# A change to a kernel

A Trainium2 kernel in raw Bass. Each change is traced through the code before it is run; then its result is given, and at the end why.

## The inputs

From the reference program:

~~~python
D_MODEL = 1024
BATCH = 1
SEQ = 512
DEPTH = 2
HEAD_DIM = 64
N_MIXERS = 4
MIX_W = D_MODEL // N_MIXERS
HEADS_PER_MIXER = MIX_W // HEAD_DIM
N_MIX_HEADS = N_MIXERS * HEADS_PER_MIXER
N_IN_PIECES = 11
IN_COLS = N_IN_PIECES * MIX_W
BLOCK = 128
SGU_CHUNK = 128
DILATED_PATTERNS = ((128, 1), (512, 4), (2048, 16))
CONV_WIDTH = 3
PEER_HEADS = 8
PEER_N_KEYS = 128
PEER_N_EXPERTS = PEER_N_KEYS * PEER_N_KEYS
PEER_HALF = 128
PEER_QUERY_DIM = 2 * PEER_HALF
PEER_TOPK = 16
PEER_TOKEN_CHUNK = 128
RMS_EPS = 1e-6
NEG = -1e30
kernel_name = "hybrid_sgu_dilated_conv_stickbreak_peer"
_drawn_inputs = setup_inputs
def setup_inputs(seed: int = 0) -> dict:
    key = jax.random.key(seed)
    ks = jax.random.split(key, 20)
    f32 = jnp.float32
    nrm = lambda k, shape, s: jax.random.normal(k, shape, f32) * s
    gain = lambda k, shape: 1.0 + 0.02 * jax.random.normal(k, shape, f32)
    return {
        "x": jax.random.normal(ks[0], (BATCH, SEQ, D_MODEL), f32),
        "g_mix_norm": gain(ks[1], (DEPTH, D_MODEL)),
        "w_in": nrm(ks[2], (DEPTH, D_MODEL, IN_COLS), D_MODEL ** -0.5),
        "w_sgu": nrm(ks[3], (DEPTH, HEADS_PER_MIXER, SGU_CHUNK, SGU_CHUNK), SGU_CHUNK ** -0.5),
        "b_sgu": gain(ks[4], (DEPTH, HEADS_PER_MIXER, SGU_CHUNK)),
        "g_sgu_v": gain(ks[5], (DEPTH, MIX_W)),
        "g_q_dil": gain(ks[6], (DEPTH, HEAD_DIM)),
        "g_k_dil": gain(ks[7], (DEPTH, HEAD_DIM)),
        "conv_w": nrm(ks[8], (DEPTH, CONV_WIDTH, MIX_W), CONV_WIDTH ** -0.5),
        "g_q_sb": gain(ks[9], (DEPTH, HEAD_DIM)),
        "g_k_sb": gain(ks[10], (DEPTH, HEAD_DIM)),
        "g_head_out": gain(ks[11], (DEPTH, D_MODEL)),
        "w_out": nrm(ks[12], (DEPTH, D_MODEL, D_MODEL), D_MODEL ** -0.5),
        "g_ffn_norm": gain(ks[13], (DEPTH, D_MODEL)),
        "w_peer_q": nrm(ks[14], (DEPTH, D_MODEL, PEER_HEADS * PEER_QUERY_DIM), D_MODEL ** -0.5),
        "peer_sub_keys": nrm(ks[15], (DEPTH, PEER_HEADS, 2, PEER_N_KEYS, PEER_HALF), PEER_HALF ** -0.5),
        "peer_u": nrm(ks[16], (DEPTH, PEER_N_EXPERTS, D_MODEL), D_MODEL ** -0.5),
        "peer_v": nrm(ks[17], (DEPTH, PEER_N_EXPERTS, D_MODEL), PEER_HEADS ** -0.5),
    }
def setup_inputs(seed=0):
    import zlib
    import numpy as np
    out = dict(_drawn_inputs(seed))
    spreads = {}
    factors = {'b_sgu': 4.161,
     'g_sgu_v': 3.565,
     'g_q_dil': 2.987,
     'g_k_dil': 2.895,
     'g_q_sb': 3.794,
     'g_k_sb': 3.767}
    for name, (base, spread) in spreads.items():
        noise = np.random.default_rng([zlib.crc32(name.encode()), seed]).standard_normal(out[name].shape)
        drawn = base * np.exp(spread * noise) if base else spread * noise
        out[name] = __import__('jax').numpy.asarray(drawn.astype(out[name].dtype))
    for name, factor in factors.items():
        out[name] = (out[name] * factor).astype(out[name].dtype)
    return out
~~~

## The kernel

This version passes the check below. Parts that the changes do not touch are left out, as marked.

~~~python
from contextlib import ExitStack
import numpy as np
import concourse.bass as bass
from concourse import mybir
F32 = mybir.dt.float32
U32 = mybir.dt.uint32
I32 = mybir.dt.int32
ALU = mybir.AluOpType
ACT = mybir.ActivationFunctionType
AX = mybir.AxisListType
P = 128
D = 1024
SEQ = 512
DEPTH = 2
NC = SEQ // P
STEPS = DEPTH * NC
KD = D // P
H, HD = 4, 64
MW = H * HD
PW = 256
N_IN, N_OUT, N_Q = 11, D // PW, 8
PIECES = N_IN + N_OUT + N_Q
PH, TOPK = 8, 16
SLOTS = PH * TOPK
HEADS = STEPS * PH
EPS = 1e-6
NEG = -1e30
FAR = 1e33
SLOPES = [2.0 ** (-8.0 * (h + 1) / H) for h in range(H)]
LOWEST = -3.0e38
ROOT_MAGIC = 0x5F3759DF
NEWTON = 4
IN_ORDER = [2, 3, 8, 9, 4, 10, 0, 1, 5, 6, 7]
DV, BV, SU, SV, CB = 4, 5, 6, 7, 8
NB = 12
W_EARLY = 12
NW = 2
ND = 4
NS = 3
GROUPS = [((0,), -90, 1.0, 1.0), ((1,), 22, 0.85, 1.05), ((2, 3), 131, 0.64, 1.2), ((4, 5), 336, 0.9, 1.3),
          ((6, 7), 594, 0.9, 1.5)]
GROUP_OF = {s: steps for steps, *_ in GROUPS for s in steps}
def mixer_parts(s, at):
    p = [("act", at + t, part, 0) for t, part in
         ((10, "v squares"), (19, "conv taken"), (46, "cat squares"), (49, "catT"))]
    p += [("pe", at + t, part, 0) for t, part in ((18, "conv"), (21, "sgu"), (44, "stick out"), (48, "catT"))]
    p += [("dve", at + t, part, 0) for t, part in
          ((11, "sgu in"), (15, "conv"), (19.5, "dil out"), (22, "sgu"), (45, "stick out"), (47, "cat"))]
    for h in range(H):
        o = at + 4 * h
        p += [("pe", o, "scores", h), ("dve", o + 1, "bias", h), ("act", o + 2, "dil exp", h),
              ("dve", o + 3, "weigh", h), ("pe", o + 4, "dil T", h), ("act", o + 5, "dil taken", h),
              ("pe", o + 6, "dil out", h)]
    for i in range(s % NC + 1):
        o = at + 20 + 6 * i
        p += [("pe", o, "logits", i), ("act", o + 1, "logits", i), ("dve", o + 2, "softplus", i),
              ("pe", o + 3, "sums", i), ("dve", o + 4, "exponent", i), ("act", o + 5, "stick exp", i)]
    return p
def top_parts(at):
    return [("pe", at, "key scores"), ("act", at + 0.5, "key scores"), ("dve", at + 1, "top keys"),
            ("dve", at + 2, "top pairs"), ("act", at + 3, "gate exp"), ("dve", at + 4, "gate")]
def front_parts(steps):
    p, a, n = [], steps[0], len(steps)
    def add(parts, s):
        p.extend((eng, t, part, s, i) for eng, t, part, i in parts)
    for j, s in enumerate(steps):
        o = 4 * j
        add([("act", o, "norm1", 0), ("dve", o + 1, "norm1", 0), ("pe", o + 2, "hT1", 0), ("act", o + 3, "hT1", 0)], s)
    start = 4 * n
    for i in range(N_IN):
        o = start + 2 * n * i
        add([("pe", o, "piece", i), ("act", o + n, "piece", i)], a)
    for j, s in enumerate(steps):
        o = start + 8 * n + 6 * j
        add([("act", o, "qk squares", 0), ("dve", o + 1, "qk", 0), ("pe", o + 3, "qk", 0), ("act", o + 4, "qk taken", 0)], s)
    mix = 18 if n == 1 else 50
    for j, s in enumerate(steps):
        add(mixer_parts(s, mix + 50 * j), s)
    out = mix + 50 * n
    for i in range(N_OUT):
        add([("pe", out + 1.5 * n * i, "piece", N_IN + i), ("dve", out + 1.5 * n * i + n, "out", i)], a)
    second = out + 6 * n - 1
    for j, s in enumerate(steps):
        o = second + 4 * j
        add([("act", o, "norm2", 0), ("dve", o + 1, "norm2", 0), ("pe", o + 2, "hT2", 0), ("act", o + 3, "hT2", 0)], s)
    top = second + 4 * n
    for h in range(PH):
        o = top + (5 * n - n // 2) * h
        add([("pe", o, "piece", N_IN + N_OUT + h), ("act", o + n, "queries", h)], a)
        for j, s in enumerate(steps):
            p.extend((eng, t, part, s, h) for eng, t, part in top_parts(o + n + 1 + 4 * j))
    return p, top
def part_tables():
    tables = {"act": [], "pe": [], "dve": []}
    for steps, start, rate, top_rate in GROUPS:
        parts, top = front_parts(steps)
        for eng, t, part, s, i in parts:
            tables[eng].append((start + rate * min(t, top) + top_rate * max(t - top, 0), part, s, i))
    return {eng: sorted(rows, key=lambda row: row[0]) for eng, rows in tables.items()}
PARTS = part_tables()
FIRST_SLOT = int(min(row[0] for rows in PARTS.values() for row in rows)) - 1
def at_slot(eng, slot):
    return [row[1:] for row in PARTS[eng] if slot <= row[0] < slot + 1]
def numbers(eng, *names):
    rows = [row[1:] for row in PARTS[eng] if row[1] in names]
    return {row: n for n, row in enumerate(rows)}
PIECE_NO = {(s, i): n for (_, s, i), n in numbers("pe", "piece").items()}
PIECE_LIST = list(PIECE_NO)
TOP_NO = {(s, h): n for (_, s, h), n in numbers("dve", "top pairs").items()}
QUERY_NO = {(s, h): n for (_, s, h), n in numbers("act", "queries").items()}
NORM_NO = {(part, s): n for (part, s, _), n in numbers("dve", "norm1", "qk", "sgu in", "cat", "norm2").items()}
NORMED_NO = {(part, s): n for (part, s, _), n in numbers("dve", "norm1", "cat", "norm2").items()}
PSO_NO = {key: n for n, key in enumerate(
    k for k in numbers("pe", "dil out", "sgu", "sums", "stick out") if k[0] != "dil out" or k[2] == 0)}
PSS_LIST = list(numbers("pe", "scores", "logits", "key scores"))
HN_LIST = [(part, s) for part, s, _ in numbers("dve", "norm1", "qk", "sgu in", "cat", "norm2")]
BATCH_NO, _batches = {}, 0
for _part, _s, _i in numbers("pe", "hT1", "qk", "dil T", "conv", "catT", "hT2"):
    BATCH_NO[_part, _s, _i] = _batches
    _batches += 1 if _part in ("dil T", "conv") else 2
def vector_rows(J):
    return BUSY_ROWS.get(J, (3, 7, 11, 15))
BUSY_ROWS = {J: (1, 3, 5, 7, 9, 11, 13, 15) for J in range(8, 15)}
BUSY_ROWS.update({J: (7, 15) for lo, hi in ((15, 20), (30, 36), (46, 53)) for J in range(lo, hi)})
V_NO, _counts = {}, [0, 0]
for _J in range(HEADS):
    for _k in range(TOPK):
        _by = int(_k in vector_rows(_J))
        V_NO[_J, _k] = _by, _counts[_by]
        _counts[_by] += 1
def v_rows(J, by):
    return sum(V_NO[K, k][0] == by for K in range(J) for k in range(TOPK))
C_ID, C_TRI, C_ONE, C_DELTA = 0, P, 2 * P, 3 * P
C_MULT = C_DELTA + SEQ
C_STRICT = C_MULT + SEQ
C_NEG = C_STRICT + P
C_TRIL = C_NEG + P
C_IOTA = C_TRIL + P
C_WIDTH = C_IOTA + TOPK
# ... lines 140 to 147 left out
        + ((delta >= 0) & (delta % 16 == 0))
    c[:, C_DELTA:C_DELTA + SEQ] = np.where(mult > 0, delta, FAR)
    c[:, C_MULT:C_MULT + SEQ] = mult
    c[:, C_STRICT:C_STRICT + P] = row < col
    c[:, C_NEG:C_NEG + P] = np.where(row < col, 0.0, NEG)
    c[:, C_TRIL:C_TRIL + P] = row <= col
    c[:, C_IOTA:C_IOTA + TOPK] = np.arange(TOPK)
    return c
def gather_plan():
    plan = []
    for J in range(HEADS + 1):
        for k in range(TOPK):
            if J < HEADS:
                plan.append(("u", J, k))
            if J >= 1:
                plan.append(("v", J - 1, k))
    return plan
def trunk(nc, x_in, cst_in, w_in, w_out, w_q, subkeys, w_sgu, b_sgu, conv_w, g_mix, g_head, g_ffn,
          g_sgu, g_qd, g_kd, g_qs, g_ks, *rest):
    tables_u, tables_v, out = rest[:DEPTH], rest[DEPTH:2 * DEPTH], rest[2 * DEPTH]
    plan = gather_plan()
    at = {g: q for q, g in enumerate(plan)}
    with ExitStack() as ctx:
        def sb(name, shape, dt=F32):
            return ctx.enter_context(nc.sbuf_tensor(name, shape, dt))
        def ps(name, shape):
            return ctx.enter_context(nc.psum_tensor(name, shape, F32))
        def sem(name):
            return ctx.enter_context(nc.semaphore(name))
        x = sb("x", [P, NC, D])
        ring = sb("ring", [P, NB, D])
        wr = sb("wr", [P, NW, KD, PW])
        cst = sb("cst", [P, C_WIDTH])
        gain_f = sb("gain_f", [P, D])
        gain_t = sb("gain_t", [P, 2, KD])
        g64 = sb("g64", [P, 4, HD])
        gsv = sb("gsv", [P, MW])
        sgw = sb("sgw", [P, H, P])
        sgb = sb("sgb", [P, H])
        cvw = sb("cvw", [P, 2, 3])
        sub = sb("sub", [P, 2 * PH, P])
        hn = sb("hn", [P, D])
        hT = sb("hT", [P, KD, 2 * P])
        htok = sb("htok", [P, NS, D])
        tm = sb("tm", [P, 2, 6, MW])
        fm = sb("fm", [P, 3, 2, 2, P])
        vd = sb("vd", [P, NC, MW])
        vs = sb("vs", [P, NC, MW])
        kdT = sb("kdT", [P, 2, SEQ])
        ksT = sb("ksT", [P, 2, SEQ])
        qdT = sb("qdT", [P, 2, 2, P])
        qsT = sb("qsT", [P, 2, 2, P])
        sq = hn
        cat = sb("cat", [P, 4, MW])
        prob = sb("prob", [P, 2, SEQ])
        probT = sb("probT", [P, 2, SEQ])
        zs, soft = prob, probT
        later = sb("later", [P, SEQ])
        stick = sb("stick", [P, NC, SEQ])
        yc = sb("yc", [P, 2, P + 2])
        cv = sb("cv", [P, 2, P])
        ss = sb("ss", [P, 16])
        rs = sb("rs", [P, 16])
        nt = sb("nt", [P, 2, 16])
        nmax = sb("nmax", [P, H])
        den = sb("den", [P, H])
        rden = sb("rden", [P, H])
        qT = sb("qT", [P, 2, 2, 2 * P])
        sc = sb("sc", [P, 2, 2, P])
        sc2 = sb("sc2", [P, 2 * P])
        sv = sb("sv", [P, 2, TOPK])
        si = sb("si", [P, 2, TOPK], U32)
        cand = sb("cand", [P, TOPK, TOPK])
        top = sb("top", [P, TOPK])
        pos = sb("pos", [P, 3, TOPK], U32)
        hot = sb("hot", [P, 2, TOPK, TOPK])
        pick = sb("pick", [P, 2, TOPK])
        idx = sb("idx", [P, NS, SLOTS], I32)
        gate = sb("gate", [P, NS, SLOTS])
        gsum = sb("gsum", [P, 1])
        rsum = sb("rsum", [P, 1])
        adot = sb("adot", [P, SLOTS])
        gl = sb("gl", [P, TOPK])
        wgt = sb("wgt", [P, 2, TOPK])
        diag = sb("diag", [P, ND, P])
        psY = ps("psY", [P, D])
        psP = ps("psP", [P, 2, 512])
        psT = ps("psT", [P, 2, 512])
        psS = ps("psS", [P, 512])
        psO = ps("psO", [P, 512])
        ident = cst[:, C_ID:C_ID + P]
        one = cst[:, C_ONE:C_ONE + 1]
        s_cst = sem("s_cst")
        s_x = [sem(f"s_x{c}") for c in range(NC)]
        s_par = sem("params_loaded")
        s_late = sem("late_params_loaded")
        w_landed = [sem(f"w_landed{i}") for i in range(NW)]
        we_landed = [sem(f"we_landed{i}") for i in range(NB // 2)]
        g_landed = [sem(f"g_landed{i}") for i in range(NB)]
        piece_used = sem("piece_used")
        piece_ready = sem("piece_ready")
        psp_act = sem("psp_act")
        psp_dve = sem("psp_dve")
        tp_ready = sem("tp_ready")
        tp_taken = sem("tp_taken")
        sumsq = sem("sumsq")
        normed = sem("normed")
        qk_done = sem("qk_done")
        scored = sem("scored")
        biased = sem("biased")
        expd = sem("expd")
        weighed = sem("weighed")
        dil_out = sem("dil_out")
        z_half = sem("z_half")
        z_ready = sem("z_ready")
        z_taken = sem("z_taken")
        softed = sem("softed")
        sum_ready = sem("sum_ready")
        lesser = sem("lesser")
        sticked = sem("sticked")
        sb_out = sem("sb_out")
        pso_free = sem("pso_free")
        sgu_in = sem("sgu_in")
        sgu_out = sem("sgu_out")
        conv_done = sem("conv_done")
        cat_sq = sem("cat_sq")
        x_mixed = sem("x_mixed")
        s_scores = sem("s_scores")
        s_taken = sem("s_taken")
        top_exp = sem("top_exp")
        idx_ready = sem("idx_ready")
        gate_ready = sem("gate_ready")
        qk_squared = sem("qk_squared")
        v_squared = sem("v_squared")
        cat_squared = sem("cat_squared")
        dotted = sem("dotted")
        a_gelu = sem("a_gelu")
        w_ready = sem("w_ready")
        diag_ready = sem("diag_ready")
        v_used = sem("v_used")
        vx_used = sem("vx_used")
        x_done = sem("x_done")
        s_out = sem("s_out")
        dve_chain, act_chain = sem("dve_chain"), sem("act_chain")
        def uses_before(s):
            return sum(t % NC + 1 for t in range(s))
        def piece_at(G):
            if G < W_EARLY:
                n = NB // 2
                return (ring[:, 2 * (G % n):2 * (G % n) + 2].rearrange("p a (k w) -> p (a k) w", w=PW),
                        we_landed[G % n], 16 * (G // n + 1), G - n + 1)
            return wr[:, G % NW], w_landed[G % NW], 16 * ((G - W_EARLY) // NW + 1), G - NW + 1 if G >= W_EARLY + NW else 0
        def psp_sem(i):
            return psp_dve if N_IN <= i < N_IN + N_OUT else psp_act
        def psp_freed(G):
            freed = psp_sem(PIECE_LIST[G][1])
            return freed, sum(psp_sem(i) is freed for _, i in PIECE_LIST[:G + 1])
        def hn_free(part, s):
            n = HN_LIST.index((part, s))
            if n == 0:
                return None
            part, s = HN_LIST[n - 1]
            if part == "sgu in":
                return sumsq, NORM_NO["sgu in", s] + 1
            return tp_ready, BATCH_NO[{"norm1": "hT1", "qk": "qk", "cat": "catT", "norm2": "hT2"}[part], s, 0] + 2
        def pss_free(part, s, i):
            n = PSS_LIST.index((part, s, i))
            if n == 0:
                return None
            part, s, i = PSS_LIST[n - 1]
            return {"scores": (biased, H * s + i + 1), "logits": (z_taken, uses_before(s) + i + 1),
                    "key scores": (s_taken, TOP_NO.get((s, i), 0) + 1)}[part]
        def wait_for(eng, what):
            if what is not None:
                eng.wait_ge(*what)
        block = ctx.enter_context(nc.Block())
        @block.sync
        def _(sp):
            def parameters(l):
                for dst, src in ((gain_t[:, 0], g_mix), (gain_t[:, 1], g_head), (sgb, b_sgu), (cvw, conv_w)):
                    sp.dma_start(dst[:], src[l]).then_inc(s_par, 16)
                for dst, g in ((g64[:, 0], g_qd), (g64[:, 1], g_kd), (g64[:, 2], g_qs), (g64[:, 3], g_ks), (gsv, g_sgu)):
                    sp.dma_start(dst[:], g[l].partition_broadcast(P)).then_inc(s_par, 16)
            def late_parameters(l):
                sp.dma_start(sgw[:], w_sgu[l]).then_inc(s_late, 16)
                sp.dma_start(gain_f[:], g_ffn[l].partition_broadcast(P)).then_inc(s_late, 16)
                sp.dma_start(sub[:], subkeys[l]).then_inc(s_late, 16)
            sp.dma_start(x[:, 0], x_in[0:P]).then_inc(s_x[0], 16)
            sp.dma_start(cst[:], cst_in).then_inc(s_cst, 16)
            parameters(0)
            for G, (s, i) in enumerate(PIECE_LIST):
                l = s // NC
                if (s, i) == (NC, 0):
                    sp.wait_ge(idx_ready, PH * s)
                    parameters(l)
                    late_parameters(l)
                if G == NB // 2:
                    late_parameters(0)
                    for c in range(1, NC):
                        sp.dma_start(x[:, c], x_in[c * P:(c + 1) * P]).then_inc(s_x[c], 16)
                place, there, _, used = piece_at(G)
                if used > 0:
                    sp.wait_ge(piece_used, used)
                src = w_in[l, i] if i < N_IN else w_out[l, i - N_IN] if i < N_IN + N_OUT else w_q[l, i - N_IN - N_OUT]
                sp.dma_start(place, src).then_inc(there, 16)
            for c in range(NC):
                sp.wait_ge(x_done, STEPS - NC + c + 1)
                sp.dma_start(out[c * P:(c + 1) * P], x[:, c]).then_inc(s_out, 16)
            sp.wait_ge(s_out, 16 * NC)
        N_PAR, N_LATE = 9 * 16, 3 * 16
        @block.gpsimd
        def _(pool):
            for q, (kind, J, k) in enumerate(plan):
                s, h = divmod(J, PH)
                if kind == "u" and k == 0:
                    pool.wait_ge(idx_ready, TOP_NO[s, h] + 1)
                    if J == 0:
                        pool.wait_ge(piece_used, W_EARLY)
                if q >= NB:
                    k0, J0, i0 = plan[q - NB]
                    if k0 == "u":
                        pool.wait_ge(dotted, TOPK * J0 + i0 + 1)
                    else:
                        by, m = V_NO[J0, i0]
                        pool.wait_ge(vx_used if by else v_used, m + 1)
                table = (tables_u if kind == "u" else tables_v)[s // NC]
                n = h * TOPK + k
                pool.indirect_dma_start(out=ring[:, q % NB], out_offset=None, in_=table,
                                        in_offset=bass.IndirectOffsetOnAxis(ap=idx[:, s % NS, n:n + 1], axis=0)
                                        ).then_inc(g_landed[q % NB], 16)
        def landed(eng, g):
            q = at[g]
            eng.wait_ge(g_landed[q % NB], 16 * (q // NB + 1))
        @block.scalar
        def _(act):
            made = [0]
            def link(ins):
                made[0] += 1
                ins.then_inc(act_chain, 1)
                act.wait_ge(act_chain, made[0])
            def take_batch(b, dst, width=512):
                act.wait_ge(tp_ready, b + 1)
                nc.scalar.activation(dst, psT[:, b % 2, :width], ACT.Copy).then_inc(tp_taken, 1)
            def row_sumsq(s):
                l, c = divmod(s, NC)
                link(nc.scalar.activation(sq[:], x[:, c], ACT.Square, accum_out=ss[:, 0:1]))
                act.sem_inc(sumsq, 1)
            def take_hT(part, s, first, gain):
                j, G = GROUP_OF[s].index(s), PIECE_NO[GROUP_OF[s][0], first]
                o = slice(j * P, (j + 1) * P)
                if G:
                    act.wait_ge(piece_used, G)
                for b in range(2):
                    n = BATCH_NO[part, s, 0] + b
                    act.wait_ge(tp_ready, n + 1)
                    if gain is None:
                        last = nc.scalar.activation(hT[:, 4 * b:4 * b + 4, o],
                                                    psT[:, n % 2].rearrange("p (k t) -> p k t", t=P), ACT.Copy)
                    else:
                        for k in range(4):
                            last = nc.scalar.activation(hT[:, 4 * b + k, o], psT[:, n % 2, k * P:(k + 1) * P], ACT.Copy,
                                                        scale=gain_t[:, gain, 4 * b + k:4 * b + k + 1])
                    last.then_inc(tp_taken, 1)
            def front(s, part, i):
                l, c = divmod(s, NC)
                j = GROUP_OF[s].index(s)
                if part == "norm1":
                    if s == 0:
                        act.wait_ge(s_cst, 16)
                    if c == 0:
                        act.wait_ge(s_par, N_PAR * (l + 1))
                    act.wait_ge(s_x[c], 16)
                    if l:
                        act.wait_ge(x_done, s - NC + 1)
                    wait_for(act, hn_free("norm1", s))
                    row_sumsq(s)
                elif part == "hT1":
                    take_hT("hT1", s, 0, 0)
                elif part == "piece":
                    G, n = PIECE_NO[s, i], len(GROUP_OF[s])
                    act.wait_ge(piece_ready, G + 1)
                    if i == 0 and s:
                        act.wait_ge(cat_sq, s)
                    src = psP[:, G % 2, :n * PW].rearrange("p (j w) -> p j w", j=n)
                    if i < 4:
                        dst = tm[:, :n, i]
                    elif i in (DV, BV):
                        dst = (vd if i == DV else vs)[:, c:c + n]
                        if l:
                            act.wait_ge(sb_out, NC * l)
                    elif i in (SU, SV):
                        dst = tm[:, :n, 4 + i - SU]
                    else:
                        src = psP[:, G % 2, :n * PW].rearrange("p (b j t) -> p b j t", b=2, j=n)
                        dst = fm[:, i - CB, :, :n]
                    nc.scalar.activation(dst, src, ACT.Gelu_apprx_tanh if i in (SU, SV) else ACT.Copy).then_inc(psp_act, 1)
                elif part == "qk squares":
                    wait_for(act, hn_free("qk", s))
                    act.wait_ge(*psp_freed(PIECE_NO[GROUP_OF[s][0], 3]))
                    nc.scalar.activation(sq[:], tm[:, j, 0:4].rearrange("p a b -> p (a b)"), ACT.Square).then_inc(qk_squared, 1)
                elif part == "qk taken":
                    for m, (dq, dk) in enumerate(((qdT, kdT), (qsT, ksT))):
                        n = BATCH_NO["qk", s, 0] + m
                        act.wait_ge(tp_ready, n + 1)
                        v = psT[:, n % 2].rearrange("p (a b) -> p a b", a=4)
                        nc.scalar.activation(dq[:, j], v[:, 0:2], ACT.Copy)
                        nc.scalar.activation(dk[:, :, c * P:(c + 1) * P], v[:, 2:4], ACT.Copy).then_inc(tp_taken, 1)
                elif part == "v squares":
                    wait_for(act, hn_free("sgu in", s))
                    act.wait_ge(*psp_freed(PIECE_NO[GROUP_OF[s][0], SV]))
                    nc.scalar.activation(sq[:, :MW], tm[:, j, 5], ACT.Square).then_inc(v_squared, 1)
                elif part == "dil exp":
                    w = (c + 1) * P
                    act.wait_ge(biased, H * s + i + 1)
                    nc.scalar.activation(prob[:, i % 2, :w], prob[:, i % 2, :w], ACT.Exp,
                                         bias=nmax[:, i:i + 1]).then_inc(expd, 1)
                elif part == "dil taken":
                    w = (c + 1) * P
                    if i >= 2:
                        act.wait_ge(dil_out, H * s + i - 1)
                    elif s:
                        act.wait_ge(sticked, uses_before(s))
                        act.wait_ge(sum_ready, uses_before(s))
                    take_batch(BATCH_NO["dil T", s, i], probT[:, i % 2, :w], w)
                elif part == "logits":
                    if i > c:
                        return
                    u = uses_before(s) + i
                    act.wait_ge(z_ready, u + 1)
                    if i == 0:
                        act.wait_ge(dil_out, H * (s + 1))
                    if i >= 2:
                        act.wait_ge(sticked, u - 1)
                        act.wait_ge(softed, u)
                        act.wait_ge(sum_ready, u - 1)
                    link(nc.scalar.activation(soft[:, u % 2], psS[:], ACT.Abs))
                    nc.scalar.activation(zs[:, u % 2], psS[:], ACT.Copy)
                    link(nc.scalar.activation(soft[:, u % 2], soft[:, u % 2], ACT.Exp, scale=-1.0))
                    nc.scalar.activation(soft[:, u % 2], soft[:, u % 2], ACT.Ln, bias=one).then_inc(z_taken, 1)
                elif part == "stick exp":
                    if i > c:
                        return
                    u = uses_before(s) + i
                    act.wait_ge(lesser, u + 1)
                    if s:
                        act.wait_ge(sb_out, s)
                    nc.scalar.activation(stick[:, c - i], zs[:, u % 2], ACT.Exp).then_inc(sticked, 1)
                elif part == "conv taken":
                    if s:
                        act.wait_ge(normed, NORMED_NO["cat", s - 1] + 1)
                    take_batch(BATCH_NO["conv", s, 0], cat[:, 2], MW)
                elif part == "cat squares":
                    act.wait_ge(cat_sq, s + 1)
                    wait_for(act, hn_free("cat", s))
                    nc.scalar.activation(sq[:], cat[:].rearrange("p a b -> p (a b)"), ACT.Square).then_inc(cat_squared, 1)
                elif part == "catT":
                    take_hT("catT", s, N_IN, 1)
                elif part == "norm2":
                    wait_for(act, hn_free("norm2", s))
                    act.wait_ge(x_mixed, s + 1)
                    row_sumsq(s)
                elif part == "hT2":
                    take_hT("hT2", s, N_IN + N_OUT, None)
                elif part == "queries":
                    G, n, Q = PIECE_NO[s, N_IN + N_OUT + i], len(GROUP_OF[s]), QUERY_NO[s, i]
                    act.wait_ge(piece_ready, G + 1)
                    if Q >= 2:
                        s0, h0 = list(QUERY_NO)[Q - 2]
                        act.wait_ge(s_scores, TOP_NO[GROUP_OF[s0][-1], h0] + 1)
                    nc.scalar.activation(qT[:, Q % 2, :, :n * P], psP[:, G % 2, :n * PW].rearrange("p (b t) -> p b t", b=2),
                                         ACT.Copy).then_inc(psp_act, 1)
                elif part == "key scores":
                    T = TOP_NO[s, i]
                    if T >= 2:
                        act.wait_ge(idx_ready, T - 1)
                    act.wait_ge(s_scores, T + 1)
                    nc.scalar.activation(sc[:, T % 2].rearrange("p a b -> p (a b)"), psS[:, :2 * P],
                                         ACT.Copy).then_inc(s_taken, 1)
                elif part == "gate exp":
                    T = TOP_NO[s, i]
                    act.wait_ge(idx_ready, T + 1)
                    if T:
                        act.wait_ge(gate_ready, T)
                    g = gate[:, s % NS, i * TOPK:(i + 1) * TOPK]
                    nc.scalar.activation(g, g, ACT.Exp, accum_out=gsum[:]).then_inc(top_exp, 1)
            for slot in range(FIRST_SLOT, 0):
                for part, s, i in at_slot("act", slot):
                    front(s, part, i)
            for J in range(HEADS + 1):
                for k in range(TOPK):
                    by, m = V_NO.get((J - 1, k), (1, 0))
                    if by == 0:
                        act.wait_ge(w_ready, J)
                        if m >= ND:
                            act.wait_ge(v_used, m - ND + 1)
                        nc.scalar.activation(diag[:, m % ND], ident, ACT.Copy,
                                             scale=wgt[:, (J - 1) % 2, k:k + 1]).then_inc(diag_ready, 1)
                    for part, s, i in at_slot("act", J * TOPK + k):
                        front(s, part, i)
                if J < HEADS:
                    act.wait_ge(dotted, TOPK * (J + 1))
                    if J:
                        act.wait_ge(w_ready, J)
                    nc.scalar.activation(gl[:], adot[:, J % PH * TOPK:(J % PH + 1) * TOPK],
                                         ACT.Gelu_apprx_tanh).then_inc(a_gelu, 1)
        @block.tensor
        def _(pe):
            def transposes(b, srcs):
                if b >= 2:
                    pe.wait_ge(tp_taken, b - 1)
                for i, src in enumerate(srcs):
                    last = nc.tensor.transpose(psT[:, b % 2, i * P:(i + 1) * P], src, ident)
                last.then_inc(tp_ready, 1)
            def project(s, i):
                G, n = PIECE_NO[s, i], len(GROUP_OF[s])
                w, there, value, _ = piece_at(G)
                pe.wait_ge(there, value)
                if G >= 2:
                    pe.wait_ge(*psp_freed(G - 2))
                bank = psP[:, G % 2]
                if CB <= i < N_IN or i >= N_IN + N_OUT:
                    for b in range(2):
                        for k in range(KD):
                            last = nc.tensor.matmul(bank[:, b * n * P:(b + 1) * n * P], w[:, k, b * P:(b + 1) * P],
                                                    hT[:, k, :n * P], start=(k == 0), stop=(k == KD - 1))
                else:
                    for j in range(n):
                        for k in range(KD):
                            last = nc.tensor.matmul(bank[:, j * PW:(j + 1) * PW], hT[:, k, j * P:(j + 1) * P], w[:, k],
                                                    start=(k == 0), stop=(k == KD - 1))
                last.then_inc(piece_ready, 1)
                pe.wait_ge(piece_ready, G + 1)
                pe.sem_inc(piece_used, 1)
            def score(s, h):
                l, c = divmod(s, NC)
                j = GROUP_OF[s].index(s)
                if h == 0:
                    pe.wait_ge(tp_taken, BATCH_NO["qk", s, 0] + 2)
                wait_for(pe, pss_free("scores", s, h))
                r = slice(HD * (h % 2), HD * (h % 2) + HD)
                nc.tensor.matmul(psS[:, :(c + 1) * P], qdT[r, j, h // 2], kdT[r, h // 2, :(c + 1) * P],
                                 start=True, stop=True).then_inc(scored, 1)
            def logits(s, i):
                l, c = divmod(s, NC)
                u = uses_before(s) + i
                j = GROUP_OF[s].index(s)
                wait_for(pe, pss_free("logits", s, i))
                kc = c - i
                for h in (0, 2, 1, 3):
                    if h == 1:
                        last.then_inc(z_half, 1)
                        pe.wait_ge(z_half, u + 1)
                    r = slice(HD * (h % 2), HD * (h % 2) + HD)
                    last = nc.tensor.matmul(psS[:, h * P:(h + 1) * P], ksT[r, h // 2, kc * P:(kc + 1) * P],
                                            qsT[r, j, h // 2], start=True, stop=True)
                last.then_inc(z_ready, 1)
            def pso_wait(part, s, i):
                if PSO_NO[part, s, i]:
                    pe.wait_ge(pso_free, PSO_NO[part, s, i])
            def front(s, part, i):
                l, c = divmod(s, NC)
                j = GROUP_OF[s].index(s)
                if part in ("hT1", "catT", "hT2"):
                    n = NORMED_NO[{"hT1": "norm1", "catT": "cat", "hT2": "norm2"}[part], s]
                    pe.wait_ge(normed, n + 1)
                    for b in range(2):
                        transposes(BATCH_NO[part, s, 0] + b, [hn[:, (4 * b + k) * P:(4 * b + k + 1) * P] for k in range(4)])
                elif part == "piece":
                    if i in (0, N_IN, N_IN + N_OUT):
                        b = {0: "hT1", N_IN: "catT", N_IN + N_OUT: "hT2"}[i]
                        pe.wait_ge(tp_taken, BATCH_NO[b, GROUP_OF[s][-1], 0] + 2)
                    project(s, i)
                elif part == "qk":
                    pe.wait_ge(qk_done, s + 1)
                    for b in range(2):
                        transposes(BATCH_NO["qk", s, 0] + b, [hn[:, (4 * b + k) * P:(4 * b + k + 1) * P] for k in range(4)])
                elif part == "scores":
                    score(s, i)
                elif part == "dil T":
                    pe.wait_ge(weighed, H * s + i + 1)
                    transposes(BATCH_NO["dil T", s, i], [prob[:, i % 2, b * P:(b + 1) * P] for b in range(c + 1)])
                elif part == "dil out":
                    pe.wait_ge(tp_taken, BATCH_NO["dil T", s, i] + 1)
                    if i == 0:
                        pso_wait("dil out", s, 0)
                        pe.wait_ge(*psp_freed(PIECE_NO[GROUP_OF[s][0], DV]))
                    for j in range(c + 1):
                        last = nc.tensor.matmul(psO[:, i * HD:(i + 1) * HD], probT[:, i % 2, j * P:(j + 1) * P],
                                                vd[:, j, i * HD:(i + 1) * HD], start=(j == 0), stop=(j == c))
                    last.then_inc(dil_out, 1)
                elif part == "logits":
                    if i <= c:
                        logits(s, i)
                elif part == "sums":
                    u = uses_before(s) + i
                    pe.wait_ge(softed, u + 1)
                    pso_wait("sums", s, i)
                    last = nc.tensor.matmul(psO[:], cst[:, C_TRI:C_TRI + P], soft[:, u % 2], start=True, stop=(i == 0))
                    if i:
                        last = nc.tensor.matmul(psO[:], cst[:, C_ONE:C_ONE + P], later[:], start=False, stop=True)
                    last.then_inc(sum_ready, 1)
                elif part == "stick out":
                    pe.wait_ge(sticked, uses_before(s + 1))
                    pso_wait("stick out", s, 0)
                    for h in range(H):
                        for j in range(c + 1):
                            last = nc.tensor.matmul(psO[:, h * HD:(h + 1) * HD], stick[:, j, h * P:(h + 1) * P],
                                                    vs[:, j, h * HD:(h + 1) * HD], start=(j == 0), stop=(j == c))
                    last.then_inc(sb_out, 1)
                elif part == "sgu":
                    pe.wait_ge(sgu_in, s + 1)
                    pso_wait("sgu", s, 0)
                    for h in range(H):
                        last = nc.tensor.matmul(psO[:, h * HD:(h + 1) * HD], sgw[:, h], tm[:, j, 5, h * HD:(h + 1) * HD],
                                                start=True, stop=True)
                    last.then_inc(sgu_out, 1)
                elif part == "conv":
                    pe.wait_ge(conv_done, s + 1)
                    transposes(BATCH_NO["conv", s, 0], [cv[:, 0], cv[:, 1]])
                elif part == "key scores":
                    a = GROUP_OF[s][0]
                    pe.wait_ge(s_late, N_LATE * (l + 1))
                    pe.wait_ge(*psp_freed(PIECE_NO[a, N_IN + N_OUT + i]))
                    wait_for(pe, pss_free("key scores", s, i))
                    for b in range(2):
                        last = nc.tensor.matmul(psS[:, b * P:(b + 1) * P], qT[:, QUERY_NO[a, i] % 2, b, j * P:(j + 1) * P],
                                                sub[:, 2 * i + b], start=True, stop=True)
                    last.then_inc(s_scores, 1)
            pe.wait_ge(s_cst, 16)
            for slot in range(FIRST_SLOT, 0):
                for part, s, i in at_slot("pe", slot):
                    front(s, part, i)
# ... lines 680 to 697 left out
        def _(dve):
            v = nc.vector
            made = [0]
            def link(ins):
                after(mark(ins))
            def mark(ins):
                made[0] += 1
                ins.then_inc(dve_chain, 1)
                return made[0]
            def after(number):
                dve.wait_ge(dve_chain, number)
            def root(n, width, terms):
                m, r, t, u = ss[:, :width], rs[:, :width], nt[:, 0, :width], nt[:, 1, :width]
                dve.wait_ge(sumsq, n)
                link(v.tensor_scalar(t, m, 1.0 / terms, EPS, ALU.mult, ALU.add))
                link(v.tensor_scalar(r.bitcast(I32), t.bitcast(I32), -0.5, float(ROOT_MAGIC), ALU.mult, ALU.add))
                for _ in range(NEWTON):
                    link(v.scalar_tensor_tensor(out=u, in0=r, scalar=-0.5, in1=r, op0=ALU.mult, op1=ALU.mult))
                    link(v.tensor_tensor(u, u, t, ALU.mult))
                    link(v.scalar_tensor_tensor(out=r, in0=u, scalar=1.5, in1=r, op0=ALU.add, op1=ALU.mult))
            def per_head(t, heads):
                return t[:, :heads].unsqueeze(2).broadcast_to([P, heads, HD])
# ... lines 720 to 734 left out
            def across_heads(o):
                return cst[:, o:o + P].unsqueeze(1).broadcast_to([P, H, P])
            def front(s, part, i):
# ... lines 738 to 854 left out
                elif part == "out":
                    G, n = PIECE_NO[s, N_IN + i], len(GROUP_OF[s])
                    dve.wait_ge(piece_ready, G + 1)
                    xs = x[:, c:c + n, i * PW:(i + 1) * PW]
                    v.tensor_tensor(xs, xs, psP[:, G % 2, :n * PW].rearrange("p (j w) -> p j w", j=n),
# ... lines 860 to 867 left out
                elif part == "top keys":
                    T = TOP_NO[s, i]
# ... lines 870 to 897 left out
                if part == "stick out":
                    dve.wait_ge(tp_taken, BATCH_NO["conv", s, 0] + 1)
                    dve.wait_ge(pso_free, PSO_NO["stick out", s, 0] + 1)
                    dve.sem_inc(cat_sq, 1)
                if part == "out" and i == N_OUT - 1:
                    dve.wait_ge(psp_dve, psp_freed(PIECE_NO[s, N_IN + i])[1])
                    dve.sem_inc(x_mixed, len(GROUP_OF[s]))
            def add_peer(s):
                dve.wait_ge(v_used, v_rows(PH * (s + 1), 0))
                dve.wait_ge(vx_used, v_rows(PH * (s + 1), 1))
                v.tensor_tensor(x[:, s % NC], x[:, s % NC], psY[:], ALU.add).then_inc(x_done, 1)
# ... lines 909 to 941 left out
def kernel(x, g_mix_norm, w_in, w_sgu, b_sgu, g_sgu_v, g_q_dil, g_k_dil, conv_w, g_q_sb, g_k_sb, g_head_out,
# ... lines 943 to 945 left out
    def pieces(w):
        w = np.asarray(w)
        return w.reshape(DEPTH, KD, P, -1, PW).transpose(0, 3, 2, 1, 4)
# ... lines 949 to 968 left out
    for name, a in ins.items():
        a = np.ascontiguousarray(a)
        arrays["in_" + name] = a
        args.append(nc.dram_tensor("in_" + name, a.shape, mybir.dt.from_np(a.dtype), kind="ExternalInput").ap())
    args.append(nc.dram_tensor("out", (SEQ, D), F32, kind="ExternalOutput").ap())
# ... lines 974 to 977 left out
~~~

## The check

Each version is built for the chip and then run in the instruction-level simulator with its race detector on. The run must end, and the outputs must be finite and agree with the reference within bounds. A version can fail by a data race, a semaphore race, a deadlock, NaN or inf, wrong values, a read of memory that it has not written, or a refusal by the build. The simulator fills memory that was never written with NaN and refuses most reads of bytes that still belong to an earlier tile.

## Change 1, to the kernel above

~~~diff
--- before.py
+++ after.py
@@ -37,7 +37,7 @@
 NW = 2
 ND = 4
 NS = 3
-GROUPS = [((0,), -90, 1.0, 1.0), ((1,), 22, 0.85, 1.05), ((2, 3), 131, 0.64, 1.2), ((4, 5), 336, 0.9, 1.3),
+GROUPS = [((0,), -90, 1.0, 1.0), ((1,), 17, 0.85, 1.05), ((2, 3), 125, 0.67, 1.2), ((4, 5), 336, 0.9, 1.3),
           ((6, 7), 594, 0.9, 1.5)]
 GROUP_OF = {s: steps for steps, *_ in GROUPS for s in steps}
 def mixer_parts(s, at):
~~~

### Trace

1. The diff has one hunk, in `GROUPS`. Group `(1,)` starts at 17 instead of 22. Group `(2, 3)` starts at 125 instead of 131, with rate 0.67 instead of 0.64. No shape or buffer changes. The instruction order on ACT, PE and DVE changes, and with it `PIECE_NO` and the wait counts for `hT`, `psP`, `qT` and `psp_act`.

2. Group `(2, 3)` against its neighbours.
   - Group 1 has n=1, so `out` = 68, `second` = 73 and `top` = 77. Its last query piece is at t = 77+35 = 112, which gives 17 + 0.85·77 + 1.05·35 = 119.2, with its ACT take at 120.25.
   - Group `(2, 3)` begins at 125, after both.
   - Its own `top` is 169 and its last query piece is at 125 + 0.67·169 + 1.2·63 = 313.83, before 336 (it was 314.76).
   - Query pieces stay separate at these two borders.

3. Group 0 against group 1 on PE.
   - Group 0 query pieces are at -90+77+5h = -13+5h: h=6 at 17, h=7 at 22.
   - Group 1 `norm1` is at 17, PE `hT1` at 18.7, ACT `hT1` at 19.55. Its pieces are at 17 + 0.85·(4+2i): 20.4, 22.1, 23.8, 25.5.
   - With start 22 the first of these was 25.4, after the last group 0 piece. Now it precedes it.
   - Numbering: 11+4+7 = 22 group 0 pieces take G = 0..21. Then (1, 0) is G=22, (0, query 7) is G=23, (1, 1) is G=24 and (1, 2) is G=25.

4. Does `hT` still hold step 0 when query 7 reads it? `take_hT` does `act.wait_ge(piece_used, G)` with G=22, which covers only pieces 0..21. It then overwrites `hT[:, :, 0:128]` with step 1. G=22 waits for `tp_taken` of that batch, and G=23, later on PE, reads `hT[:, k, :n * P]`. Query 7 of step 0 is therefore computed from step 1's tokens. That access is ordered, but the values are wrong.

5. ACT order of the takes. A group 1 piece is taken at 17 + 0.85·(5+2i): (1, 0) at 21.25 and (1, 1) at 22.95. `queries` (0, 7) is at -90+113 = 23. ACT thus takes G=22, G=24, G=23, whereas PE produces 22, 23, 24.

6. Can this order deadlock? G=24 waits on `psp_freed(22)`.
   - `psp_act` counts: group 0 contributes 11+7 = 18 before G=22, so G=22 has value 19, G=23 has 20 and G=24 has 21.
   - PE reaches G=24 once the count is 19, which the take of (1, 0) gives. ACT's wait for `piece_ready` 25 is then met.
   - `queries` waits for `piece_ready` 24 and for `s_scores` of query 5, whose key scores are at 14. No cycle here.

7. Is the bank of G=23 protected?
   - G=25 goes to bank 25 % 2 = 1, the bank of G=23. Its wait is `pe.wait_ge(*psp_freed(G - 2))`, that is `psp_act` >= 20.
   - The twentieth increment comes from ACT's take of (1, 1), G=24, in bank 0. The `queries` activation that reads bank 1 makes the twenty-first.
   - PE may therefore start the matmuls of (1, 2) into `psP[:, 1]` while ACT still reads query 7 there.

8. Does another wait order them?
   - The weight slot for G=25 waits only on `piece_used` 24, which PE raises.
   - `hT` was taken at 19.55. The diag work printed on ACT comes at the front of each slot, so nothing needed by slot 23 is made after `queries`.
   - PE's part of the peer loop is partly left out, but no printed wait places (1, 2) behind the read. Both touch the same bank and quadrants, which the Trainium skill on PSUM describes as an unarbitrated collision between engines.

9. A second victim is `key scores` (0, 7) on PE, at 24. It waits on `psp_freed(23)`, again 20, then reads `qT[:, 1]` (query 7 is odd), which `queries` is still writing. This read is also unordered with its writer.

10. Weighing: the wrong `hT` contents of step 4 are certain, but would show only in the final comparison. The unordered PE write and ACT read of `psP` bank 1 occurs during the run, right after ACT's take of (1, 1), and the detector meets it first. No deadlock was found ahead of it. The forecast is a data race between (1, 2) and `queries` (0, 7), with wrong values behind it.

Verdict before the run: it fails with a data race (chance of passing: 3 in 100).

### Result

The version failed with a data race.

~~~text
PsumBankConflict: PSUM bank conflict (core 0): PE WRITE(psP) and the earlier Activation READ(psP) both use PSUM bank 3, partitions 0-31, and nothing orders them: the earlier instruction is Activation instruction #92 and engine PE is only synchronized with Activation instructions through #91.
Prior Instruction I-8763 : ACT Activation wait:S[s_scores]>=6 out=[dt.float32@qT_set+512:[[1024, 128], [256, 2], [1, 128]]] in=[dt.float32@psP_set+512:[[1024, 128], [1, 256]], 0, 1, 0] func=ActivationFunctionType.Copy  update:S[psp_act]++1
Current Instruction I-13096 :  PE Matmult wait:S[psp_act]>=20 out=[dt.float32@psP_set+512:[[1024, 128], [1, 256]]] in=[dt.float32@wr_set+2048:[[4096, 128], [1, 256]], dt.float32@hT_set:[[2048, 128], [1, 128]]] start_tensor_calc=True stop_tensor_calc=False tile_size=(128, 128) tile_position=(0, 0) 
~~~

## Trying a fix

Step 7 found it: the Matmult waiting for `psp_act` >= 20 is (1, 2), G=25, and Activation #92, waiting for `s_scores` >= 6, reads query 7 from the same `psP` half. Start 17 interleaves the groups; group 0's pieces must finish first.

~~~diff
--- before.py
+++ after.py
@@ -38,5 +38,5 @@
 ND = 4
 NS = 3
-GROUPS = [((0,), -90, 1.0, 1.0), ((1,), 17, 0.85, 1.05), ((2, 3), 125, 0.67, 1.2), ((4, 5), 336, 0.9, 1.3),
+GROUPS = [((0,), -90, 1.0, 1.0), ((1,), 20, 0.85, 1.05), ((2, 3), 125, 0.67, 1.2), ((4, 5), 336, 0.9, 1.3),
           ((6, 7), 594, 0.9, 1.5)]
 GROUP_OF = {s: steps for steps, *_ in GROUPS for s in steps}
~~~

With start 20, piece (1, 0) is at 23.4 on PE and 24.25 on ACT, after query 7 at 22 and 23. It becomes G=23, so `take_hT` also waits for query 7. That wait sits at 22.55 on ACT, in PE's slot 22, so the diag for that slot is already issued. Group 1's last query piece is at 122.2, before 125. The left-out peer loop on PE remains the main risk of a deadlock. Chance of passing: 85 in 100.

The patched version passed the check.

The pass confirms the order of groups 0 and 1 that start 20 gives; the `hT` reading was not tested alone, and the patched version was not run on a chip. The patch cures the fault. It gives up three of the five slots by which group 1 was moved forward, and keeps group `(2, 3)` as changed. Counting ACT's order in `psp_freed` would make the waits on the bank of `psP` and on `qT` right, but leave step 4's overwrite.

## Why change 1 failed

The rule comes from the code: `psp_freed` counts in `PIECE_LIST` order, which is PE's, so one counter frees a slot rightly only if ACT takes the pieces in that order too. Before the change, start 22 kept all of group 0's pieces ahead of group 1's on both engines.

A chip is exposed too: the PSUM skill page says the hardware does not arbitrate a bank shared by two engines, and colliding reads mostly return wrong data. The `hT` overwrite would also spoil query 7 there (not run).

The trace in hindsight. The forecast was right, and steps 5 and 7, which decide it, hold.

Step 9 rests on left-out lines: ACT makes a diag at slot 24 after `queries`, and a PE wait on it before `key scores` could order that read, so "also unordered" is undecided. Step 8's doubt about an unseen wait before (1, 2) is settled: none orders it.

Step 4's `hT` fault follows from the code (not run). The patched version lacks it: query 7 is G=22 there, and step 1's `take_hT` waits for 23 finished pieces.

To carry over. When a start time moves in a schedule table whose waits are counts over a list, recompute where the groups overlap and check that the consuming engine still takes the pieces in the producer's order. Check too that the shared operand (`hT` here) is not replaced before the last piece that reads it.
